# A change to a kernel

A Trainium2 kernel in Tile for eight cores. Each change is traced through the code before it is run; then its result is given, and at the end why.

## The inputs

From the reference program:

~~~python
D_MODEL = 1024
BATCH = 1
SEQ = 1024
DEPTH = 1
N_BRANCH = 3
A_WIDTH = D_MODEL
A_GROUPS = 4
A_CHUNK = 128
B_HEADS = 8
B_HEAD_DIM = 64
B_WIDTH = B_HEADS * B_HEAD_DIM
Q_BLOCK = 128
C_HEADS = 8
C_HEAD_DIM = 64
C_WIDTH = C_HEADS * C_HEAD_DIM
C_DECAY_LORA = 64
C_AAA_LORA = 64
C_MV_LORA = 32
C_GATE_LORA = 128
C_GN_EPS = 64e-5
D_FF = ((8 * D_MODEL // 3 + 255) // 256) * 256
A_COLS = 2 * A_WIDTH
B_COLS = 3 * B_WIDTH + B_HEADS
C_COLS = 3 * C_WIDTH + C_DECAY_LORA + C_AAA_LORA + C_GATE_LORA
G_COLS = N_BRANCH * D_MODEL
IN_COLS = A_COLS + B_COLS + C_COLS + G_COLS
IN_SPLITS = (A_COLS, A_COLS + B_COLS, A_COLS + B_COLS + C_COLS)
B_SPLITS = (B_WIDTH, 2 * B_WIDTH, 3 * B_WIDTH)
C_SPLITS = (C_WIDTH, 2 * C_WIDTH, 3 * C_WIDTH, 3 * C_WIDTH + C_DECAY_LORA,
            3 * C_WIDTH + C_DECAY_LORA + C_AAA_LORA)
NORM_EPS = 1e-6
LN_EPS = 1e-5
kernel_name = 'hybrid_gated_gmlp_fox_rwkv7'
_first_inputs = setup_float32
_narrow_inputs = setup_float32
~~~

The reference program's inputs, by name, type and shape, before any split over the cores:

~~~text
x: bfloat16 [1, 1024, 1024]
norm_mix: bfloat16 [1, 1024]
w_in: bfloat16 [1, 1024, 8456]
gate_bias: bfloat16 [1, 3, 1024]
a_ln_g: bfloat16 [1, 1024]
a_ln_b: bfloat16 [1, 1024]
a_w_s: bfloat16 [1, 4, 128, 128]
a_b_s: bfloat16 [1, 4, 128]
b_f_bias: bfloat16 [1, 8]
c_mu: bfloat16 [1, 1792]
c_w0: bfloat16 [1, 512]
c_w_up: bfloat16 [1, 64, 512]
c_a0: bfloat16 [1, 512]
c_a_up: bfloat16 [1, 64, 512]
c_g_up: bfloat16 [1, 128, 512]
c_k_k: bfloat16 [1, 512]
c_k_a: bfloat16 [1, 512]
c_r_k: bfloat16 [1, 8, 64]
c_lnx_g: bfloat16 [1, 512]
c_lnx_b: bfloat16 [1, 512]
c_v0: bfloat16 [0, 512]
c_v_down: bfloat16 [0, 512, 32]
c_v_up: bfloat16 [0, 32, 512]
p_a: bfloat16 [1, 1024, 1024]
p_b: bfloat16 [1, 512, 1024]
p_c: bfloat16 [1, 512, 1024]
w_out: bfloat16 [1, 1024, 1024]
norm_ffn: bfloat16 [1, 1024]
w_gate_up: bfloat16 [1, 1024, 5632]
w_down: bfloat16 [1, 2816, 1024]
norm_final: bfloat16 [1024]
~~~

## The kernel

This version passes the check below. Parts that the changes do not touch are left out, as marked.

~~~python
import contextlib
import numpy as np
import ml_dtypes
import concourse.bass as bass
from concourse import mybir
BF = mybir.dt.bfloat16
F32 = mybir.dt.float32
AF = mybir.ActivationFunctionType
ALU = mybir.AluOpType
AX = ("core_a", "core_b", "hbm")
GRP = [list(range(8))]
B0, C0, G0 = 2048, 3592, 5384
# ... lines 13 to 45 left out
    return np.concatenate(arrs, axis=1).astype(ml_dtypes.bfloat16), off
def kernel(tc, ins, outs):
    nc = tc.nc
    V, S, G, T, DQ = nc.vector, nc.scalar, nc.gpsimd, nc.tensor, nc.sync
# ... lines 50 to 52 left out
    SYNC = mybir.DependencyInfo(mybir.DependencyClass.Sync, mybir.DependencyReason.DATA)
    def act(out, in_, f, **kw):
        return S.activation(out, in_, f, **kw)
    def after(a, b):
        tc.add_manual_dep(a.ins, b.ins.name, NOSYNC, reason="table order")
    with contextlib.ExitStack() as es:
# ... lines 59 to 62 left out
        p1 = s1.enter_context(tc.sbuf_pool(name="p1", bufs=1))
        s0 = es.enter_context(contextlib.ExitStack())
        p0 = s0.enter_context(tc.sbuf_pool(name="p0", bufs=1, side="right"))
        pid = DQ.partition_id()
        def bank(dt=F32, tag="cr"):
            return ps.tile([128, 512 if dt == F32 else 1024], dt, tag=tag, name=tag, bufs={"cr": 3, "sb": 2, "fl": 1, "nt": 2}[tag])
        def fbank(dt=F32):
            return bank(dt, "fl")
        def nbank(dt=F32):
            return bank(dt, "nt")
        C = cp.tile([128, tab.shape[1]], BF, name="ctab_s")
        def cst(k):
            o, n = off[k]
            return C[:, o:o + n]
# ... lines 77 to 79 left out
        rx_u = cp.tile([128, 8, 128], BF, name="rx_u")
        rx_v = cp.tile([128, 8, 128], BF, name="rx_v")
        rx_g = cp.tile([128, 8, 384], BF, name="rx_g")
        rx_yb = cp.tile([128, 8, 64], BF, name="rx_yb")
        rx_yc = cp.tile([64, 8, 128], BF, name="rx_yc")
        asT = cp.tile([128, 512], BF, name="asT")
        vec = cp.tile([128, 40], F32, name="vec")
        vom = cp.tile([128, 40], F32, name="vom")
        vhf = cp.tile([128, 40], F32, name="vhf")
        sc = cp.tile([128, 8], F32, name="sc")
        up = cp.tile([128, 8, 128], BF, name="up")
        vp = cp.tile([128, 8, 128], BF, name="vp")
        gp = cp.tile([128, 8, 384], BF, name="gp", tag="gp")
        payb = cp.tile([128, 8, 64], BF, name="payb")
        payc = cp.tile([64, 1024], BF, name="payc")
        xT = p0.tile([128, 8, 1024], BF, name="xT")
        Wlo = p0.tile([128, 8, 256], BF, name="Wlo")
        WF = p0.tile([128, 8, 1], BF, name="WF")
        W5 = p0.tile([128, 8, 320], BF, name="W5")
        WU = p0.tile([128, 8, 704], BF, name="WU")
        wup = p1.tile([128, 64], BF, name="wup")
        gupw = p1.tile([128, 64], BF, name="gupw")
        stg = p1.tile([40, 128], BF, name="stg")
        fbt = p1.tile([1, 1], BF, name="fbt")
        bsr = p1.tile([1, 512], BF, name="bsr")
        win = ins["w_in"][0].rearrange("(k p) n -> p k n", p=128)
        x = ins["x"][0]
        DQ.dma_start(out=C[:, 0:128], in_=tabd[:, 0:128])
        stga = p1.tile([10, 128], BF, name="stga")
        DQ.dma_start(out=stga[0:8, :], in_=ins["norm_mix"][0].rearrange("(k p) -> k p", p=128))
        DQ.dma_start(out=stga[8:10, :], in_=ins["c_mu"][0, 1536:1792].rearrange("(k p) -> k p", p=128))
        xtags = ["ar", "bmat", "kmat", "R1", "WZ"]
        xin = []
        for i in range(8):
            xin.append(p1.tile([128, 1024], BF, tag=xtags[i % 5], name="xin"))
        for i in range(4):
            DQ.dma_start(out=xin[i][:], in_=x[i * 128:(i + 1) * 128, :])
        DQ.dma_start(out=xo[:], in_=x[bass.ds(pid * 128, 128), :])
        for i in range(4, 8):
            xl = DQ.dma_start(out=xin[i][:], in_=x[i * 128:(i + 1) * 128, :])
        after(DQ.dma_start(out=Wlo[:], in_=win[:, :, C0 + 1536:C0 + 1792]), xl)
        for j, o in enumerate((C0 + 512, C0, C0 + 1024, B0, B0 + 512)):
            DQ.dma_start(out=W5[:, :, j * 64:(j + 1) * 64], in_=win[:, :, bass.ds(pid * 64 + o, 64)])
            if j == 1:
                cmu3 = ins["c_mu"][0, 0:1536].rearrange("(r j) -> r j", r=3)[:, bass.ds(pid * 64, 64)]
                DQ.dma_start(out=stg[7:10, :].rearrange("o (a j) -> o a j", a=2), in_=cmu3[:, None, :].to_broadcast([3, 2, 64]))
                DQ.dma_start(out=stg[10:13, :], in_=ins["gate_bias"][0].rearrange("b (k p) -> (b k) p", p=128)[bass.ds(pid * 3, 3), :])
                DQ.dma_start(out=WF[:], in_=win[:, :, bass.ds(pid + (B0 + 1536), 1)])
                DQ.dma_start(out=wup[0:64, :], in_=ins["c_w_up"][0])
                DQ.dma_start(out=wup[64:128, :], in_=ins["c_a_up"][0])
        DQ.dma_start(out=C[:, 128:], in_=tabd[:, 128:])
# ... lines 131 to 139 stand in the diff
        V.memset(sc[:, 2:3], 0.5 * float(np.log(65536.0)))
        V.memset(sc[:, 3:4], -0.5)
        V.memset(sc[:, 4:5], 1.0)
        eps6, epsg, kkb, mhalf, one1 = (sc[:, i:i + 1] for i in range(5))
        def rpow(dst, src, eps):
            G.tensor_scalar(out=dst, in0=src, scalar1=eps, scalar2=None, op0=ALU.add)
            G.tensor_tensor(out=dst, in0=dst, in1=mhalf, op=ALU.pow)
        for j, k in enumerate(("c_k_k", "c_w0", "c_a0", "c_k_a", "c_lnx_g", "c_lnx_b")):
            G.dma_start(out=stg[j:1 + j, :].rearrange("o (a j) -> o a j", a=2), in_=ins[k][0:1, None, :].to_broadcast([1, 2, 64]))
        G.dma_start(out=stg[6:7, :].rearrange("o (a j) -> o a j", a=2), in_=ins["c_r_k"][0][0:1, None, :].to_broadcast([1, 2, 64]))
        G.dma_start(out=stg[13:21, :], in_=ins["norm_ffn"][0].rearrange("(k p) -> k p", p=128))
        G.dma_start(out=fbt[:], in_=ins["b_f_bias"][0:1, :])
        G.dma_start(out=bsr[:], in_=ins["a_b_s"][0].rearrange("g t -> (g t)")[None, :])
        gm = cp.tile([128, 8], F32, name="gm")
        vn_ = ["kk", "w0", "a0", "ka", "lxg", "lxb", "rk", "mur", "muk", "muv"]
        ix = {n: 10 + i for i, n in enumerate(vn_)}
        def vc(n, t=vec):
            return t[:, ix[n]:ix[n] + 1]
        gffn = vec[:, 23:31]
        def sl(h):
            return slice(64 * h, 64 * h + 64)
        def cs(g):
            return slice(64 * g, 64 * g + 64)
        def v3(t, b=64):
            return t[:].rearrange("p (a b) -> p a b", b=b)
# ... lines 165 to 176 left out
            j = p1.tile([128, 1024], BF, tag="prT", name="sqa", bufs=2)
            act(j[:], xs[i][:], AF.Square, accum_out=ssx[:, i:i + 1])
        def sq_v(i):
            j = p1.tile([128, 1024], BF, tag="pr", name="sqv", bufs=2)
# ... lines 181 to 184 left out
        def scale(i, e=None):
# ... lines 186 to 194 left out
        def evac(h, k, e):
            src = pts[h][k // 2][:, (k % 2) * 512:(k % 2) * 512 + 512]
            dst = xT[:, k, h * 512:h * 512 + 512]
# ... lines 198 to 201 left out
        def hs_mm(j):
            p = bank()
            for k in range(8):
                for h in range(2):
                    T.matmul(p[sl(h), :], W5[:, k, j * 64:(j + 1) * 64], xT[:, k, h * 512:h * 512 + 512], start=(k == 0), stop=(k == 7))
            return p
        def hs_a(t, p, mu):
            act(t[:], p[:], AF.Copy, scale=vc(mu, vom))
        def hs_v(t, p, mu):
            V.scalar_tensor_tensor(out=t[:, 1:512], in0=p[:, 0:511], scalar=vc(mu), in1=t[:, 1:512], op0=ALU.mult, op1=ALU.add)
            V.scalar_tensor_tensor(out=t[64:128, 0:1], in0=p[0:64, 511:512], scalar=vc(mu)[0:64, :], in1=t[64:128, 0:1], op0=ALU.mult, op1=ALU.add)
        kT, rT, vT = t1("kT"), t1("rT"), t1("vT")
        kks, kkr, kkT = t1("kks"), t1("kkr"), t1("kkT")
        kn8 = p1.tile([128, 8], F32, name="kn8")
        rn8 = p1.tile([128, 8], BF, name="rn8")
# ... lines 217 to 220 left out
        fn = p1.tile([128, 8], F32, name="fn")
        fw = p1.tile([128, 40], F32, name="fw")
        fx = p1.tile([128, 8], F32, name="fx")
# ... lines 224 to 226 left out
        lop = p1.tile([128, 2, 129], BF, name="lop")
        lall = p1.tile([128, 8, 258], BF, name="lall", tag="lall")
        qa = p1.tile([128, 1024], BF, name="qa")
        ka = p1.tile([128, 1024], BF, name="ka")
        la4 = lall[:].rearrange("p r (a b) -> p r a b", a=2)
        l1, l2 = la4[:, :, 0, 0:128], la4[:, :, 1, 0:128]
        G.memset(qa[64:67, :], 1.0)
        mupf = p1.tile([128, 256], F32, name="mupf")
# ... lines 235 to 242 left out
        bulk = []
        def ld_bulk(out, in_):
            d = DQ.dma_start(out=out, in_=in_)
            prev = bulk[0] if len(bulk) < 4 else bulk[-3]
            tc.add_manual_dep(d.ins, prev.ins.name, SYNC, reason="few loads in flight")
            bulk.append(d)
        def a2a(dst, src):
            with tc.collective(replica_groups=GRP, shared_outs=[dst], sems=1) as cc:
                (recv,) = cc.sems
                cc.remote_dma_broadcast_einops(dst, src, remote_sem=recv, rearrange="R p S f -> S p R f")
                cc.wait_inc(recv, 16, acquire=[dst])
        def m4(n):
            return cst(n)[:, None, :].to_broadcast([128, 4, 128])
        def mh(n):
            return cst(n)[:, None, :].to_broadcast([128, 4, 64])
        def cA(s):
            return slice(256 * s, 256 * s + 256)
        def gA(s):
            return slice(4 * s, 4 * s + 4)
        ET = mybir.EngineType
        wgu = ins["w_gate_up"][0].rearrange("(k p) n -> p k n", p=128)
        gus = []
        def load_gu(j, pool, tag):
            t = pool.tile([128, 8, 2, 512], BF, name="gu", tag=tag)
            w = 512 if j < 5 else 256
            for s_ in range(2):
                for k in range(0, 8, 4):
# ... lines 270 to 275 stand in the diff
        for i in range(6):
            T.matmul(pwm[:], wm[:, 0:128], wm[:], start=True, stop=True)
        pva = bank(BF)
        T.transpose(pva[:, 0:10], stga[:, :], idt[0:10, 0:10])
        for i in range(8):
            T.matmul(pwm[:], wm[:, 0:128], wm[:], start=True, stop=True)
        V.tensor_copy(vec[:, 0:10], pva[:, 0:10])
        V.tensor_scalar(out=vom[:, 8:10], in0=vec[:, 8:10], scalar1=-1.0, scalar2=1.0, op0=ALU.mult, op1=ALU.add)
        V.tensor_scalar(out=gm[:], in0=vec[:, 0:8], scalar1=32.0, scalar2=None, op0=ALU.mult)
# ... lines 285 to 288 left out
        scale(0)
        scale(1)
# ... lines 291 to 307 left out
        scale(4)
        scale(5)
        scale(6)
        pt = bank(BF, "sb")
        for k in range(8):
            T.transpose(pt[:, k * 128:(k + 1) * 128], xh[4][:, k * 128:(k + 1) * 128], idt)
        sq_a(8)
        trans(5, 1, 0)
        trans(6, 1, 1)
# ... lines 317 to 323 stand in the diff
        scale(7)
        scale(8)
        pl_ = bank(F32, "sb")
        for i in range(2):
            for k in range(8):
                T.matmul(pl_[:, i * 128:(i + 1) * 128], Wlo[:, k, i * 128:(i + 1) * 128], xoT[:, k, :], start=(k == 0), stop=(k == 7))
        trans(7, 1, 2)
        trans(8, 1, 3)
# ... lines 332 to 523 stand in the diff
        for t_, n_, o_, m_ in ((pa_w, "p_a", 0, 8), (pbc_w, "p_b", 0, 4), (pbc_w, "p_c", 4, 4), (wo_w, "w_out", 0, 8)):
            for k in range(0, m_, 2):
                ld_bulk(t_[:, o_ + k:o_ + k + 2, :], ins[n_][0].rearrange("(k p) n -> p k n", p=128)[:, k:k + 2, :])
        lng = cp.tile([128, 1024], BF, name="lng")
        lnb = cp.tile([128, 1024], BF, name="lnb")
        nfin = cp.tile([128, 1024], BF, name="nfin")
        ld_bulk(lng[:], ins["a_ln_g"][0:1, :].to_broadcast([128, 1024]))
        ld_bulk(lnb[:], ins["a_ln_b"][0:1, :].to_broadcast([128, 1024]))
        ld_bulk(nfin[:], ins["norm_final"][None, :].to_broadcast([128, 1024]))
        l1v = lall[:].rearrange("p (h s q) c -> p h s q c", h=2, s=2)[:, :, :, :, 0:128]
        pa_, pw = fbank(), bank(F32, "sb")
        for h in range(2):
            T.matmul(pa_[sl(h), :], wup[64:128, :], l1[64:128, 4 * h:4 * h + 4, :], start=True, stop=True)
        for s in range(2):
# ... lines 538 to 562 stand in the diff
            for h in range(2):
                T.matmul(pk[sl(h), c * 128:(c + 1) * 128], rn8[:, 2 * c + h:2 * c + h + 1].to_broadcast([128, 64]), idt, start=True, stop=True)
        pv_ = hs_mm(2)
        for s in range(2):
            V.tensor_tensor(out=kkT[:, cA(s)], in0=kkr[:, cA(s)], in1=pk[:, cA(s)], op=ALU.mult)
# ... lines 568 to 575 stand in the diff
        def chunkmm(lt, dst, mask, s):
            p = bank()
            for g in range(4):
                for h in range(2):
                    T.matmul(p[sl(h), g * 128:(g + 1) * 128], lt[sl(h), cs(s * 4 + g)], ar[sl(h), s * 4 + g, :], start=True, stop=True)
            V.tensor_tensor(out=dst[:, gA(s), :], in0=v3(p, 128), in1=m4(mask), op=ALU.mult)
        TT = p1.tile([128, 8, 64], BF, tag="TT", name="TT", bufs=2)
        Tm = p1.tile([128, 8, 64], BF, tag="Tm", name="Tm", bufs=2)
        for s in range(2):
            p = bank()
            for g in range(4):
                for h in range(2):
                    T.matmul(p[sl(h), cs(g)], ar[sl(h), s * 4 + g, 0:64], bT[sl(h), cs(s * 4 + g)], start=True, stop=True)
            chunkmm(bT, bmat, "mbcn", s)
            V.tensor_tensor(out=Tm[:, gA(s)], in0=v3(p)[:, 0:4], in1=mh("ml1"), op=ALU.mult)
            V.tensor_tensor(out=Tm[:, gA(s)], in0=Tm[:, gA(s)], in1=mh("identh"), op=ALU.add)
            V.tensor_tensor(out=TT[:, gA(s)], in0=bmat[:, gA(s), 0:64], in1=mh("mt0"), op=ALU.mult)
            V.tensor_tensor(out=TT[:, gA(s)], in0=TT[:, gA(s)], in1=mh("identh"), op=ALU.add)
            G.tensor_tensor(out=BL[0][:, gA(s)], in0=bmat[:, gA(s), 0:64], in1=mh("mt1"), op=ALU.mult)
            fill(0.5)
        for l in range(2, 6):
# ... lines 597 to 602 stand in the diff
                for (src, dst, sc_) in ((lambda h, g: ar[sl(h), g, 0:64], R1[:, :, 0:64], 1.0), (lambda h, g: bT[sl(h), cs(g)], nat["b"][:], -0.5)):
                    p = bank(BF, "sb")
                    for h, g in HG:
                        T.transpose(p[sl(h), cs(g)], src(h, g), idt[sl(h), sl(h)])
                    yield 0.27
                    act(dst, p[:, 0:512].rearrange("p (a b) -> p a b", b=64), AF.Copy, scale=sc_)
            vcT = t1("vcT", tag="vcT")
            pvc = bank(F32, "sb")
            T.matmul(pvc[:], cst("cen"), vT[:], start=True, stop=True)
            yield 0.27
            act(vcT[:], pvc[:], AF.Copy)
            for s in range(2):
                p = bank(F32, "sb")
                for g in range(4):
                    for h in range(2):
                        T.matmul(p[sl(h), g * 128:(g + 1) * 128], kaT[sl(h), cs(s * 4 + g)], ar[sl(h), s * 4 + g, :], start=True, stop=True)
                yield 0.3
                V.tensor_tensor(out=kmat[:, gA(s), :], in0=v3(p, 128), in1=m4("mbc"), op=ALU.mult)
            for (src, dst) in ((vcT, nat["v"]), (kaT, nat["k"])):
                p = bank(BF, "sb")
                for h, g in HG:
                    T.transpose(p[sl(h), cs(g)], src[sl(h), cs(g)], idt[sl(h), sl(h)])
                yield 0.27
                act(dst[:], p[:, 0:512].rearrange("p (a b) -> p a b", b=64), AF.Copy)
            p = bank(F32, "sb")
            for h, g in HG:
# ... lines 629 to 645 stand in the diff
            act(gT[:], pg[:], AF.Copy)
            V.scalar_tensor_tensor(out=bon[:], in0=bon[:], scalar=vc("lxb"), in1=gT[:], op0=ALU.add, op1=ALU.mult)
# ... lines 648 to 654 stand in the diff
                for h in range(2):
                    gg = q * 4 + g
                    T.matmul(dst[sl(h), cs(g)], lf[sl(h), gg, :], rf[sl(h), gg, :], start=first, stop=first or g == 3)
        def evq(q, dst, src):
            if q == 0:
                V.tensor_copy(dst, src)
            else:
                act(dst, src, AF.Copy)
        def pq4(p):
            return p[:, 0:256].rearrange("p (a b) -> p a b", b=64)
        for l in range(5):
            X = p1.tile([128, 8, 64], BF, tag="X", name="X", bufs=2)
            TTn = p1.tile([128, 8, 64], BF, tag="TT", name="TT", bufs=2)
            Tn = p1.tile([128, 8, 64], BF, tag="Tm", name="Tm", bufs=2) if l < 4 else None
            for q in range(2):
                pX = bank()
                for h in range(2):
# ... lines 672 to 678 stand in the diff
                    half_mm(pM, TT, X, q, True)
                    evq(q, Tn[:, gA(q), :], pq4(pM))
            for q in range(2):
# ... lines 682 to 691 stand in the diff
            for g in range(4):
                for h in range(2):
                    T.matmul(p[sl(h), g * 128:(g + 1) * 128], TT[sl(h), gg * 4 + g, :], R1[sl(h), gg * 4 + g, :], start=True, stop=True)
            evq(gg, WZ[:, gg * 4:gg * 4 + 4, :], v3(p, 128))
        fill(0.6)
        MT = p1.tile([128, 8, 64], BF, name="MT", tag="ath")
        QT = p1.tile([128, 8, 64], BF, name="QT", tag="kkT")
        Nx = p1.tile([128, 8, 128], F32, name="Nx", tag="lall")
        St = p1.tile([128, 8, 128], BF, name="St", tag="F1")
        Se = p1.tile([128, 64], BF, name="Se")
        G.memset(Nx[:, :, 64:128], 0.0)
        pM, pN, pQ = bank(), bank(), bank()
        for h in range(2):
            T.matmul(pM[sl(h), :], idt[sl(h), sl(h)], idh[sl(h), None, :].to_broadcast([64, 8, 64]), start=True, stop=False)
        for h, g in HG:
            T.matmul(pM[sl(h), cs(g)], WZ[sl(h), g, 0:64], nat["b"][sl(h), g, :], start=False, stop=(g == 7))
# ... lines 708 to 712 left out
        V.tensor_tensor(out=Nx[:, :, 0:64], in0=v3(pN), in1=eL[:, :, None].to_broadcast([128, 8, 64]), op=ALU.mult)
# ... lines 714 to 720 left out
        py, pz = bank(), bank(F32, "sb")
        for g in range(8):
            p = bank()
            for h in range(2):
                if g < 7 or h == 0:
                    T.matmul(p[sl(h), 0:128], MT[sl(h), g, :], St[sl(h), g, :], start=True, stop=True)
            if g < 7:
                V.scalar_tensor_tensor(out=St[:, g + 1, :], in0=p[:, 0:128], scalar=eL[:, g:g + 1], in1=Nx[:, g, :], op0=ALU.mult, op1=ALU.add)
            else:
                V.scalar_tensor_tensor(out=Se[64:128, :], in0=p[0:64, 0:64], scalar=eL[0:64, g:g + 1], in1=Nx[0:64, g, 0:64], op0=ALU.mult, op1=ALU.add)
            if g == 0:
                for i, (h, g_) in enumerate(HG):
                    T.matmul(py[sl(h), cs(g_)], nat["v"][sl(h), g_, :], kmat[sl(h), g_, 64:128], start=(i < 2), stop=False)
            elif g == 1:
                for i, (h, g_) in enumerate(HG):
                    T.matmul(py[sl(h), cs(g_)], WZ[sl(h), g_, 64:128], bmat[sl(h), g_, 64:128], start=False, stop=False)
# ... lines 737 to 747 stand in the diff
        pvv = bank()
        T.matmul(pvv[:], cst("bones"), ysq[:], start=True, stop=True)
        yr = t1("yr", dt=F32, tag="F2")
        yd = t1("yd", tag="kf")
        act(yr[:], pvv[:], AF.Ln, scale=1.0 / 64, bias=epsg)
        act(yr[:], yr[:], AF.Exp, scale=-0.5)
        V.tensor_tensor(out=yd[:], in0=py[:], in1=gT[:], op=ALU.mult)
        fill(2.0)
        V.tensor_tensor(out=yd[:], in0=yd[:], in1=yr[:], op=ALU.mult)
        for h in range(2):
            V.tensor_tensor(out=payc[:, h * 512:h * 512 + 512], in0=yd[sl(h), :], in1=bon[sl(h), :], op=ALU.add)
        a2a(rx_yc[:], payc[:].rearrange("p (s f) -> p s f", f=128))
        drain(nst)
        drain(ast)
        gup = gup[0]
        V.tensor_tensor(out=v3(asT, 128), in0=v3(asT, 128), in1=m4("mup"), op=ALU.mult)
# ... lines 764 to 771 left out
        V.tensor_scalar(out=vn[:], in0=rv, scalar1=mv[:, 0:1], scalar2=mv[:, 3:4], op0=ALU.subtract, op1=ALU.mult)
        V.tensor_tensor(out=vn[:], in0=vn[:], in1=lng[:], op=ALU.mult)
        V.tensor_tensor(out=vn[:], in0=vn[:], in1=lnb[:], op=ALU.add)
# ... lines 775 to 815 left out
        p2 = es.enter_context(tc.sbuf_pool(name="p2", bufs=1, reuse_waits="tile"))
# ... lines 817 to 845 left out
        V.tensor_scalar(out=h2[:], in0=x1[:], scalar1=r2, scalar2=None, op0=ALU.mult)
# ... lines 847 to 858 left out
        for j in range(6):
            nb = 4 if j < 5 else 2
# ... lines 861 to 880 left out
        V.scalar_tensor_tensor(out=ob[:], in0=x1[:], scalar=r3, in1=nfin[:], op0=ALU.mult, op1=ALU.mult)
        every = pl.tile([128, 8, 1024], BF, name="every", tag="wa")
        with tc.collective(replica_groups=GRP, shared_outs=[every[:]], sems=1) as cc:
            (recv,) = cc.sems
            cc.remote_dma_broadcast_einops(every[:], ob[:], remote_sem=recv, repeat="R p f -> S p R f")
            cc.wait_inc(recv, 16, acquire=[every[:]])
        DQ.dma_start(out=outs[0][0].rearrange("(r p) f -> p r f", p=128), in_=every[:])
~~~

## The check

Each version is built for the chip and then run in the instruction-level simulator with its race detector on. The run must end, and the outputs must be finite and agree with the reference within bounds. A version can fail by a data race, a semaphore race, a deadlock, NaN or inf, wrong values, a read of memory that it has not written, or a refusal by the build. The simulator fills memory that was never written with NaN and refuses most reads of bytes that still belong to an earlier tile. Tile gives a tile its slot at its first write; tiles of one tag take their slots in the order in which the code first writes them, while other ready work may be reordered; a deadlock over slots is found when the kernel is built.

## Change 1, to the kernel above

~~~diff
--- before.py
+++ after.py
@@ -131,9 +131,6 @@
         DQ.dma_start(out=gupw[:], in_=ins["c_g_up"][0])
         DQ.dma_start(out=WU[:, :, 512:640], in_=win[:, :, bass.ds(pid * 128 + 1024, 128)])
         DQ.dma_start(out=WU[:, :, 640:704], in_=win[:, :, bass.ds(pid * 64 + (B0 + 1024), 64)])
-        DQ.dma_start(out=WU[:, :, 0:128], in_=win[:, :, bass.ds(pid * 128, 128)])
-        DQ.dma_start(out=WU[:, :, 128:512], in_=win[:, :, bass.ds(pid * 384 + G0, 384)])
-        DQ.dma_start_transpose(out=asT[:, None, :], in_=ins["a_w_s"][0].rearrange("g t s -> (g t) s"))
         idt = cst("ident")
         V.memset(sc[:, 0:1], 1024e-6)
         V.memset(sc[:, 1:2], 64e-5)
@@ -270,6 +267,190 @@
                     ld_bulk(t[:, k:k + 4, s_, 0:w], wgu[:, k:k + 4, 2816 * s_ + j * 512:2816 * s_ + j * 512 + w])
             gus.append(t)
         es.enter_context(tc.manual_schedule(engines={ET.PE, ET.Activation, ET.DVE, ET.Pool}))
+        side, main = [], []
+        turn = [0]
+        def fill(us):
+            while us > 0 and (side or main):
+                turn[0] ^= 1
+                q = side if side and (turn[0] or not main) else main
+                try:
+                    us -= next(q[0])
+                except StopIteration:
+                    q.pop(0)
+        def drain(g):
+            while g in side or g in main:
+                q = side if g in side else main
+                if q is main and side:
+                    fill(0.01)
+                    continue
+                try:
+                    next(q[0])
+                except StopIteration:
+                    q.pop(0)
+        def natural():
+            todo = []
+            acc = [0.0]
+            def tick(c):
+                acc[0] += c
+                if acc[0] > 0.35:
+                    acc[0] = 0.0
+                    if todo:
+                        todo.pop(0)[1]()
+                return c
+            def flush(j):
+                while todo and todo[0][0] <= j:
+                    todo.pop(0)[1]()
+            def gelu(j, dst, p, n):
+                sqt = p1.tile([128, 4, 128], BF, name="gsq", bufs=2)
+                tht = p1.tile([128, 4, 128], BF, name="gth", bufs=2)
+                sq, th = sqt[:, 0:n, :], tht[:, 0:n, :]
+                todo.append((j, lambda: act(sq, p, AF.Square, scale=0.044715 ** 0.5)))
+                todo.append((j, lambda: V.scalar_tensor_tensor(out=sq, in0=sq, scalar=1.0, in1=p, op0=ALU.add, op1=ALU.mult)))
+                todo.append((j, lambda: act(th, sq, AF.Tanh, scale=(2.0 / np.pi) ** 0.5)))
+                todo.append((j, lambda: V.scalar_tensor_tensor(out=dst, in0=th, scalar=1.0, in1=p, op0=ALU.add, op1=ALU.mult)))
+            j = 0
+            for h in range(2):
+                hs = slice(h * 512, h * 512 + 512)
+                p = nbank()
+                for k in range(8):
+                    T.matmul(p[:], W5[:, k, 192:320], xT[:, k, hs], start=(k == 0), stop=(k == 7))
+                    yield tick(0.264)
+                def ev(p=p, hs=hs):
+                    act(qa[0:64, hs], p[0:64, :], AF.Copy, scale=0.125)
+                    act(ka[0:64, hs], p[64:128, :], AF.Copy)
+                todo.append((j, ev))
+                j += 1
+            vnat = p1.tile([128, 8, 64], BF, name="vnat", tag="vnat")
+            box2.append(vnat)
+            for q in range(4):
+                flush(j - 2)
+                p = nbank()
+                pq = p[:, 0:384].rearrange("p (a b) -> p a b", b=192)
+                for i in range(2):
+                    t = q * 2 + i
+                    for k in range(8):
+                        T.matmul(pq[:, i, :], xT[:, k, t * 128:(t + 1) * 128], WU[:, k, 512:704], start=(k == 0), stop=(k == 7))
+                        yield tick(0.1)
+                todo.append((j, lambda q=q, pq=pq: act(vnat[:, q * 2:q * 2 + 2, :], pq[:, :, 128:192], AF.Copy)))
+                gelu(j, vp[:, 2 * q:2 * q + 2, :], pq[:, :, 0:128], 2)
+                if q == 3:
+                    todo.append((j, lambda: a2a(rx_v[:], vp[:])))
+                j += 1
+            for b in range(4):
+                for h in range(2):
+                    hs = slice(h * 512, h * 512 + 512)
+                    flush(j - 2)
+                    p = nbank()
+                    for k in range(8):
+                        T.matmul(p[:], WU[:, k, b * 128:(b + 1) * 128], xT[:, k, hs], start=(k == 0), stop=(k == 7))
+                        yield tick(0.264)
+                    if b == 0:
+                        gelu(j, up[:, 4 * h:4 * h + 4, :], v3(p, 128), 4)
+                        if h == 1:
+                            todo.append((j, lambda: a2a(rx_u[:], up[:])))
+                    else:
+                        todo.append((j, lambda b=b, h=h, p=p: act(gp[:, 4 * h:4 * h + 4, (b - 1) * 128:b * 128], v3(p, 128), AF.Tanh, scale=0.5, bias=vhf[:, 19 + b:20 + b])))
+                        if b == 3 and h == 1:
+                            todo.append((j, lambda: a2a(rx_g[:], gp[:])))
+                    j += 1
+            flush(j)
+            pf = nbank()
+            for t in range(8):
+                for k in range(8):
+                    T.matmul(pf[:, t:t + 1], xT[:, k, t * 128:(t + 1) * 128], WF[:, k, :], start=(k == 0), stop=False)
+                T.matmul(pf[:, t:t + 1], cst("ones")[0:1, :], fbt[:], start=False, stop=True)
+                yield 0.25
+            V.tensor_copy(fn[:], pf[:, 0:8])
+            s0.close()
+            gup.append(es.enter_context(tc.sbuf_pool(name="gup", bufs=2, side="right", reuse_waits="tile")))
+            load_gu(0, gup[0], "gu")
+            load_gu(1, gup[0], "gu")
+        gup, box2 = [], []
+        def attention():
+            S.preload_act_table_set("natural_log_exp_and_others")
+            act(fw[:, 0:8], fn[:], AF.Abs)
+            act(fw[:, 0:8], fw[:, 0:8], AF.Exp, scale=-1.0)
+            act(fw[:, 0:8], fw[:, 0:8], AF.Ln, bias=one1)
+            act(mupf[:, 0:128], cst("mup"), AF.Copy)
+            yield 0.3
+            V.scalar_tensor_tensor(out=fw[:, 8:16], in0=fn[:], scalar=0.0, in1=fw[:, 0:8], op0=ALU.min, op1=ALU.subtract)
+            V.tensor_tensor_scan(fx[:, 1:8], one1.to_broadcast([128, 7]), fw[:, 8:15], 0.0, op0=ALU.mult, op1=ALU.add)
+            pc_ = fbank()
+            T.matmul(pc_[:, 0:8], mupf[:, 0:128], fw[:, 8:16], start=True, stop=False)
+            T.matmul(pc_[:, 0:8], mupf[:, 128:256], fx[:], start=False, stop=True)
+            yield 0.3
+            c3n = p1.tile([128, 8, 4], BF, name="c3n")
+            V.tensor_scalar(out=fw[:, 16:24], in0=pc_[:, 0:8], scalar1=-1.0, scalar2=None, op0=ALU.mult)
+            for i in range(3):
+                V.tensor_copy(c3n[:, :, i], fw[:, 16:24])
+                if i < 2:
+                    V.tensor_tensor(out=fw[:, 16:24], in0=fw[:, 16:24], in1=c3n[:, :, i], op=ALU.subtract)
+            yield 0.5
+            for h in range(2):
+                p = nbank()
+                for i in range(4):
+                    T.matmul(p[64:67, i * 128:(i + 1) * 128], c3n[:, 4 * h + i, 0:3], idt, start=True, stop=True)
+                yield 0.3
+                act(ka[64:67, h * 512:h * 512 + 512], p[64:67, :], AF.Copy)
+            sts, prs, pbs = {}, {}, {}
+            vnat = box2[0]
+            for i in range(9):
+                nk = (i + 1) * 128
+                nb = (nk + 511) // 512
+                if i < 8:
+                    st = p1.tile([128, 8], F32, name="st", bufs=4)
+                    sts[i] = st
+                    pbk = []
+                    for b in range(nb):
+                        w = min(512, nk - b * 512)
+                        p = bank(F32, "sb" if i % 2 else "nt")
+                        lastb = b == nb - 1
+                        T.matmul(p[:, 0:w], qa[0:67, i * 128:(i + 1) * 128], ka[0:67, b * 512:b * 512 + w], start=True, stop=not lastb)
+                        if lastb:
+                            T.matmul(p[:, w - 128:w], idt, cst("mneg"), start=False, stop=True)
+                        pbk.append((p, w))
+                        yield 0.264
+                    pbs[i] = pbk
+                if i > 0:
+                    j = i - 1
+                    ptp = fbank(BF)
+                    prj = prs.pop(j)
+                    for b in range(j + 1):
+                        T.transpose(ptp[:, b * 128:(b + 1) * 128], prj[:, b * 128:(b + 1) * 128], idt)
+                        if b % 4 == 3:
+                            yield 0.264
+                if i < 8:
+                    for b in range(nb):
+                        p, w = pbk[b]
+                        V.tensor_reduce(out=st[:, b:b + 1], in_=p[:, 0:w], axis=mybir.AxisListType.X, op=ALU.max, negate=True)
+                    if nb == 2:
+                        V.tensor_tensor(out=st[:, 0:1], in0=st[:, 0:1], in1=st[:, 1:2], op=ALU.min)
+                if i > 0:
+                    prT = p1.tile([128, 1024], BF, name="prT", bufs=2)
+                    if j % 2:
+                        act(prT[:, 0:(j + 1) * 128], ptp[:, 0:(j + 1) * 128], AF.Copy)
+                    else:
+                        V.tensor_copy(prT[:, 0:(j + 1) * 128], ptp[:, 0:(j + 1) * 128])
+                yield 0.3
+                if i < 8:
+                    pr = p1.tile([128, 1024], BF, name="pr", bufs=2)
+                    prs[i] = pr
+                    for b in range(nb):
+                        p, w = pbk[b]
+                        act(pr[:, b * 512:b * 512 + w], p[:, 0:w], AF.Exp, bias=st[:, 0:1], accum_out=st[:, 3 + b:4 + b])
+                if i > 0:
+                    po = pbs.pop(j)[0][0]
+                    for b in range(j + 1):
+                        T.matmul(po[:, 0:64], prT[:, b * 128:(b + 1) * 128], vnat[:, b, :], start=(b == 0), stop=(b == j))
+                    sj = sts.pop(j)
+                    if j >= 4:
+                        V.tensor_tensor(out=sj[:, 3:4], in0=sj[:, 3:4], in1=sj[:, 4:5], op=ALU.add)
+                    V.reciprocal(sj[:, 5:6], sj[:, 3:4])
+                    yield 0.3
+                    act(payb[:, j, :], po[:, 0:64], AF.Copy, scale=sj[:, 5:6])
+            a2a(rx_yb[:], payb[:])
+        nst, ast = natural(), attention()
+        main += [nst, ast]
         S.preload_act_table_set("natural_log_exp_and_others")
         V.memset(fx[:, 0:1], 0.0)
         pwm = fbank()
@@ -317,7 +498,6 @@
         for k in (2, 3):
             evac(0, k, "v")
         rstd(7, 9)
-        S.preload_act_table_set("exp_and_others")
         for k in range(4, 8):
             evac(0, k, "a")
         V.tensor_tensor(out=xoT[:], in0=pt[:].rearrange("p (a b) -> p a b", b=128), in1=gm[:, :, None].to_broadcast([128, 8, 128]), op=ALU.mult)
@@ -332,192 +512,42 @@
         for i in range(2):
             mu, om = vec[:, 8 + i:9 + i], vom[:, 8 + i:9 + i]
             pi = pl_[:, i * 128:(i + 1) * 128]
-            act(lop[:, i, 0:128], pi, AF.Copy, scale=om)
-            act(lop[:, i, 128:129], pi[:, 127:128], AF.Copy, scale=mu)
+            V.tensor_scalar(out=lop[:, i, 0:128], in0=pi, scalar1=om, scalar2=None, op0=ALU.mult)
+            V.tensor_scalar(out=lop[:, i, 128:129], in0=pi[:, 127:128], scalar1=mu, scalar2=None, op0=ALU.mult)
             V.scalar_tensor_tensor(out=lop[:, i, 1:128], in0=pi[:, 0:127], scalar=mu, in1=lop[:, i, 1:128], op0=ALU.mult, op1=ALU.add)
         with tc.collective(replica_groups=GRP, shared_outs=[lall[:]], sems=1) as cc:
             (recv,) = cc.sems
             cc.remote_dma_broadcast_einops(lall[:], lop[:].rearrange("p a b -> p (a b)"), remote_sem=recv, repeat="R p f -> S p R f")
             cc.wait_inc(recv, 16, acquire=[lall[:]])
-        pf = nbank()
-        def fmm(t):
-            for k in range(8):
-                T.matmul(pf[:, t:t + 1], xT[:, k, t * 128:(t + 1) * 128], WF[:, k, :], start=(k == 0), stop=False)
-            T.matmul(pf[:, t:t + 1], cst("ones")[0:1, :], fbt[:], start=False, stop=True)
         pv = bank(BF, "sb")
         T.transpose(pv[:, 0:21], stg[0:21, :], idt[0:21, 0:21])
-        for t in range(4):
-            fmm(t)
+        fill(2.1)
         for k in range(8):
             evac(1, k, "a" if k % 2 else "v")
+        S.preload_act_table_set("exp_and_others")
         V.tensor_copy(vec[:, 10:31], pv[:, 0:21])
         V.tensor_scalar(out=vom[:, 10:31], in0=vec[:, 10:31], scalar1=-1.0, scalar2=1.0, op0=ALU.mult, op1=ALU.add)
         V.tensor_scalar(out=vhf[:, 10:31], in0=vec[:, 10:31], scalar1=0.5, scalar2=None, op0=ALU.mult)
         V.tensor_scalar(out=kfb[:], in0=vc("ka", vhf), scalar1=-1.0, scalar2=1.0, op0=ALU.mult, op1=ALU.add)
-        for t in range(4, 8):
-            fmm(t)
-        V.tensor_copy(fn[:], pf[:, 0:8])
-        streams = []
-        def fill(us):
-            while us > 0 and streams:
-                try:
-                    us -= next(streams[0])
-                except StopIteration:
-                    streams.pop(0)
-        def drain(g):
-            while g in streams:
-                fill(0.01)
-        def gelu2(dst, p, n):
-            sqt = p1.tile([128, 4, 128], BF, name="gsq", bufs=2)
-            sq = sqt[:, 0:n, :]
-            act(sq, p, AF.Square, scale=0.044715 ** 0.5)
-            V.scalar_tensor_tensor(out=sq, in0=sq, scalar=1.0, in1=p, op0=ALU.add, op1=ALU.mult)
-            tht = p1.tile([128, 4, 128], BF, name="gth", bufs=2)
-            th = tht[:, 0:n, :]
-            act(th, sq, AF.Tanh, scale=(2.0 / np.pi) ** 0.5)
-            V.scalar_tensor_tensor(out=dst, in0=th, scalar=1.0, in1=p, op0=ALU.add, op1=ALU.mult)
-        def natural():
-            pend = []
-            def step(e):
-                if pend:
-                    pend.pop()()
-                pend.append(e)
-            for h in range(2):
-                hs = slice(h * 512, h * 512 + 512)
-                p = nbank()
-                for k in range(8):
-                    T.matmul(p[:], W5[:, k, 192:320], xT[:, k, hs], start=(k == 0), stop=(k == 7))
-                    yield 0.264
-                def ev(p=p, hs=hs):
-                    act(qa[0:64, hs], p[0:64, :], AF.Copy, scale=0.125)
-                    act(ka[0:64, hs], p[64:128, :], AF.Copy)
-                step(ev)
-            vnat = p1.tile([128, 8, 64], BF, name="vnat", tag="vnat")
-            box2.append(vnat)
-            for q in range(4):
-                p = nbank()
-                pq = p[:, 0:384].rearrange("p (a b) -> p a b", b=192)
-                for i in range(2):
-                    t = q * 2 + i
-                    for k in range(8):
-                        T.matmul(pq[:, i, :], xT[:, k, t * 128:(t + 1) * 128], WU[:, k, 512:704], start=(k == 0), stop=(k == 7))
-                        yield 0.1
-                def ev(q=q, pq=pq):
-                    gelu2(vp[:, 2 * q:2 * q + 2, :], pq[:, :, 0:128], 2)
-                    act(vnat[:, q * 2:q * 2 + 2, :], pq[:, :, 128:192], AF.Copy)
-                    if q == 3:
-                        a2a(rx_v[:], vp[:])
-                step(ev)
-            for b in range(4):
-                for h in range(2):
-                    hs = slice(h * 512, h * 512 + 512)
-                    p = nbank()
-                    for k in range(8):
-                        T.matmul(p[:], WU[:, k, b * 128:(b + 1) * 128], xT[:, k, hs], start=(k == 0), stop=(k == 7))
-                        yield 0.264
-                    def ev(b=b, h=h, p=p):
-                        if b == 0:
-                            gelu2(up[:, 4 * h:4 * h + 4, :], v3(p, 128), 4)
-                            if h == 1:
-                                a2a(rx_u[:], up[:])
-                        else:
-                            act(gp[:, 4 * h:4 * h + 4, (b - 1) * 128:b * 128], v3(p, 128), AF.Tanh, scale=0.5, bias=vhf[:, 19 + b:20 + b])
-                            if b == 3 and h == 1:
-                                a2a(rx_g[:], gp[:])
-                    step(ev)
-            step(None)
-            s0.close()
-            gup.append(es.enter_context(tc.sbuf_pool(name="gup", bufs=2, side="right", reuse_waits="tile")))
-            load_gu(0, gup[0], "gu")
-            load_gu(1, gup[0], "gu")
-        gup, box2 = [], []
-        def attention():
-            S.preload_act_table_set("natural_log_exp_and_others")
-            act(fw[:, 0:8], fn[:], AF.Abs)
-            act(fw[:, 0:8], fw[:, 0:8], AF.Exp, scale=-1.0)
-            act(fw[:, 0:8], fw[:, 0:8], AF.Ln, bias=one1)
-            V.scalar_tensor_tensor(out=fw[:, 8:16], in0=fn[:], scalar=0.0, in1=fw[:, 0:8], op0=ALU.min, op1=ALU.subtract)
-            V.tensor_tensor_scan(fx[:, 1:8], one1.to_broadcast([128, 7]), fw[:, 8:15], 0.0, op0=ALU.mult, op1=ALU.add)
-            act(mupf[:, 0:128], cst("mup"), AF.Copy)
-            pc_ = fbank()
-            T.matmul(pc_[:, 0:8], mupf[:, 0:128], fw[:, 8:16], start=True, stop=False)
-            T.matmul(pc_[:, 0:8], mupf[:, 128:256], fx[:], start=False, stop=True)
-            yield 0.1
-            c3n = p1.tile([128, 8, 4], BF, name="c3n")
-            V.tensor_scalar(out=fw[:, 16:24], in0=pc_[:, 0:8], scalar1=-1.0, scalar2=None, op0=ALU.mult)
-            for i in range(3):
-                V.tensor_copy(c3n[:, :, i], fw[:, 16:24])
-                if i < 2:
-                    V.tensor_tensor(out=fw[:, 16:24], in0=fw[:, 16:24], in1=c3n[:, :, i], op=ALU.subtract)
-            yield 0.3
-            for h in range(2):
-                p = nbank()
-                for i in range(4):
-                    T.matmul(p[64:67, i * 128:(i + 1) * 128], c3n[:, 4 * h + i, 0:3], idt, start=True, stop=True)
-                yield 0.3
-                act(ka[64:67, h * 512:h * 512 + 512], p[64:67, :], AF.Copy)
-            sts, prs, prTs = {}, {}, {}
-            vnat = box2[0]
-            def scores(i):
-                nk = (i + 1) * 128
-                nb = (nk + 511) // 512
-                st = p1.tile([128, 8], F32, name="st", bufs=4)
-                sts[i] = st
-                pbk = []
-                for b in range(nb):
-                    w = min(512, nk - b * 512)
-                    p = bank(F32, "sb")
-                    lastb = b == nb - 1
-                    T.matmul(p[:, 0:w], qa[0:67, i * 128:(i + 1) * 128], ka[0:67, b * 512:b * 512 + w], start=True, stop=not lastb)
-                    if lastb:
-                        T.matmul(p[:, w - 128:w], idt, cst("mneg"), start=False, stop=True)
-                    pbk.append((p, w))
-                yield 0.264 * nb
-                for b in range(nb):
-                    p, w = pbk[b]
-                    V.tensor_reduce(out=st[:, b:b + 1], in_=p[:, 0:w], axis=mybir.AxisListType.X, op=ALU.max, negate=True)
-                if nb == 2:
-                    V.tensor_tensor(out=st[:, 0:1], in0=st[:, 0:1], in1=st[:, 1:2], op=ALU.min)
-                pr = p1.tile([128, 1024], BF, name="pr", bufs=2)
-                prs[i] = pr
-                for b in range(nb):
-                    p, w = pbk[b]
-                    act(pr[:, b * 512:b * 512 + w], p[:, 0:w], AF.Exp, bias=st[:, 0:1], accum_out=st[:, 3 + b:4 + b])
-                if nb == 2:
-                    V.tensor_tensor(out=st[:, 3:4], in0=st[:, 3:4], in1=st[:, 4:5], op=ALU.add)
-                V.reciprocal(st[:, 5:6], st[:, 3:4])
-            def probs(i):
-                nk = (i + 1) * 128
-                ptp = fbank(BF)
-                pr = prs.pop(i)
-                for b in range(i + 1):
-                    T.transpose(ptp[:, b * 128:(b + 1) * 128], pr[:, b * 128:(b + 1) * 128], idt)
-                    yield 0.066
-                prT = p1.tile([128, 1024], BF, name="prT", bufs=2)
-                prTs[i] = prT
-                V.tensor_copy(prT[:, 0:nk], ptp[:, 0:nk])
-            def outp(i):
-                po = nbank()
-                prT = prTs.pop(i)
-                for b in range(i + 1):
-                    T.matmul(po[:, 0:64], prT[:, b * 128:(b + 1) * 128], vnat[:, b, :], start=(b == 0), stop=(b == i))
-                    yield 0.033
-                act(payb[:, i, :], po[:, 0:64], AF.Copy, scale=sts.pop(i)[:, 5:6])
-            for i in range(10):
-                if i < 8:
-                    yield from scores(i)
-                if 0 <= i - 1 < 8:
-                    yield from probs(i - 1)
-                if i >= 2:
-                    yield from outp(i - 2)
-            a2a(rx_yb[:], payb[:])
-        nst = natural()
-        ast = attention()
-        streams += [nst, ast]
         pk_ = hs_mm(0)
         hs_a(kT, pk_, "muk")
-        fill(1.0)
+        hs_v(kT, pk_, "muk")
+        pr_ = hs_mm(1)
+        hs_a(rT, pr_, "mur")
+        V.tensor_scalar(out=kkr[:], in0=kT[:], scalar1=vc("kk"), scalar2=None, op0=ALU.mult)
+        V.tensor_tensor(out=kks[:], in0=kkr[:], in1=kkr[:], op=ALU.mult)
+        pkt, pk = bank(F32, "sb"), bank()
+        for c in range(4):
+            T.matmul(pkt[:, 2 * c:2 * c + 2], kks[:, c * 128:(c + 1) * 128], cst("bones")[:, 0::64], start=True, stop=True)
+        V.tensor_scalar(out=kn8[:], in0=pkt[:, 0:8], scalar1=1e-24, scalar2=None, op0=ALU.max)
+        hs_v(rT, pr_, "mur")
+        for s in range(2):
+            G.tensor_tensor(out=rn8[:, 4 * s:4 * s + 4], in0=kn8[:, 4 * s:4 * s + 4], in1=mhalf.to_broadcast([128, 4]), op=ALU.pow)
         bulk.append(V.tensor_tensor(out=la4[:, 1:8, :, 0], in0=la4[:, 1:8, :, 0], in1=la4[:, 0:7, :, 128], op=ALU.add))
+        ld_bulk(WU[:, :, 0:128], win[:, :, bass.ds(pid * 128, 128)])
+        ld_bulk(WU[:, :, 128:512], win[:, :, bass.ds(pid * 384 + G0, 384)])
+        tr_ = DQ.dma_start_transpose(out=asT[:, None, :], in_=ins["a_w_s"][0].rearrange("g t s -> (g t) s"))
+        tc.add_manual_dep(tr_.ins, bulk[0].ins.name, SYNC, reason="few loads in flight")
         pa_w = pl.tile([128, 8, 1024], BF, name="pa_w", tag="wa")
         pbc_w = pl.tile([128, 8, 1024], BF, name="pbc_w", tag="wbc")
         wo_w = pl.tile([128, 8, 1024], BF, name="wo_w", tag="wo")
@@ -538,25 +568,15 @@
             act(l1v[0:64, :, s], l1v[0:64, :, s], AF.Tanh)
             for h in range(2):
                 T.matmul(pw[sl(h), cA(s)], wup[0:64, :], l1v[0:64, h, s], start=True, stop=True)
-        hs_v(kT, pk_, "muk")
-        V.tensor_scalar(out=kkr[:], in0=kT[:], scalar1=vc("kk"), scalar2=None, op0=ALU.mult)
-        V.tensor_tensor(out=kks[:], in0=kkr[:], in1=kkr[:], op=ALU.mult)
         for s in range(2):
             act(ld[:, cA(s)], pw[:, cA(s)], AF.Tanh, scale=0.5, bias=vc("w0", vhf))
         act(ath[:], pa_[:], AF.Tanh, scale=0.5, bias=vc("a0", vhf))
-        pkt, pk = bank(F32, "sb"), bank()
-        for c in range(4):
-            T.matmul(pkt[:, 2 * c:2 * c + 2], kks[:, c * 128:(c + 1) * 128], cst("bones")[:, 0::64], start=True, stop=True)
-        V.tensor_scalar(out=kn8[:], in0=pkt[:, 0:8], scalar1=1e-24, scalar2=None, op0=ALU.max)
-        G.tensor_tensor(out=rn8[:], in0=kn8[:], in1=mhalf.to_broadcast([128, 8]), op=ALU.pow)
-        pr_ = hs_mm(1)
         act(kf[:], ath[:], AF.Identity, scale=vc("ka", vhf), bias=kfb[:])
         for s in range(2):
             V.tensor_scalar(out=ld[:, cA(s)], in0=ld[:, cA(s)], scalar1=-0.5 * EM05, scalar2=-0.5 * EM05, op0=ALU.mult, op1=ALU.add)
             V.tensor_tensor_scan(cc_[:, cA(s)], smask[:, cA(s)], ld[:, cA(s)], 0.0, op0=ALU.mult, op1=ALU.add)
             act(e2[:, cA(s)], cc_[:, cA(s)], AF.Exp, scale=-1.0)
             act(e3[:, gA(s), 1:65], v3(cc_)[:, gA(s)], AF.Exp)
-        hs_a(rT, pr_, "mur")
         act(eL[:], v3(cc_)[:, :, 63], AF.Exp)
         G.tensor_tensor(out=kp[:], in0=kT[:], in1=kf[:], op=ALU.mult)
         for c in range(4):
@@ -568,8 +588,6 @@
             V.scalar_tensor_tensor(out=bpos[:, cA(s)], in0=ath[:, cA(s)], scalar=1.0, in1=kkT[:, cA(s)], op0=ALU.add, op1=ALU.mult)
             V.tensor_tensor(out=bT[:, cA(s)], in0=bpos[:, cA(s)], in1=e2[:, cA(s)], op=ALU.mult)
             V.tensor_tensor(out=ar[:, gA(s), 0:64], in0=v3(kkT)[:, gA(s)], in1=e3[:, gA(s), 0:64], op=ALU.mult)
-            if s == 0:
-                hs_v(rT, pr_, "mur")
             V.tensor_tensor(out=ar[:, gA(s), 64:128], in0=v3(rT)[:, gA(s)], in1=e3[:, gA(s), 1:65], op=ALU.mult)
         hs_a(vT, pv_, "muv")
         fill(2.0)
@@ -597,6 +615,9 @@
             G.tensor_tensor(out=BL[l - 1][:], in0=bmat[:, :, 0:64], in1=cst("mt%d" % l)[:, None, :].to_broadcast([128, 8, 64]), op=ALU.mult)
         box = []
         def rside():
+            l2t = p1.tile([128, 8, 128], BF, name="l2t", tag="F4")
+            box.append(l2t)
+            act(l2t[:], l2, AF.Tanh, scale=0.5)
             V.tensor_tensor(out=kaT[:], in0=kp[:], in1=e2[:], op=ALU.mult)
             hs_v(vT, pv_, "muv")
             for s_ in (1,):
@@ -629,17 +650,18 @@
                 T.matmul(p[sl(h), cs(g)], kmat[sl(h), g, 0:64], nat["v"][sl(h), g, :], start=True, stop=True)
             yield 0.27
             act(R1[:, :, 64:128], v3(p), AF.Copy)
-            act(l2, l2, AF.Tanh, scale=0.5)
+        def rside2():
             rkk = t1("rkk", tag="kks")
             V.scalar_tensor_tensor(out=rkk[:], in0=rT[:], scalar=vc("rk"), in1=kp[:], op0=ALU.mult, op1=ALU.mult)
             pb_ = bank(F32, "sb")
             T.matmul(pb_[:], cst("bones"), rkk[:], start=True, stop=True)
             yield 0.27
-            V.tensor_scalar(out=l2, in0=l2, scalar1=0.5, scalar2=0.5, op0=ALU.mult, op1=ALU.add)
+            l2t = box[0]
+            V.tensor_scalar(out=l2t[:], in0=l2t[:], scalar1=0.5, scalar2=0.5, op0=ALU.mult, op1=ALU.add)
             V.tensor_tensor(out=bon[:], in0=pb_[:], in1=vT[:], op=ALU.mult)
             pg = bank(F32, "sb")
             for h in range(2):
-                T.matmul(pg[sl(h), :], gupw[:], l2[:, 4 * h:4 * h + 4, :], start=True, stop=True)
+                T.matmul(pg[sl(h), :], gupw[:], l2t[:, 4 * h:4 * h + 4, :], start=True, stop=True)
             yield 0.27
             gT = t1("gT", tag="e2")
             box.append(gT)
@@ -648,7 +670,7 @@
             V.tensor_scalar(out=gT[:], in0=gT[:], scalar1=vc("lxg"), scalar2=None, op0=ALU.mult)
         bon = t1("bon", tag="kkr")
         rst = rside()
-        streams.insert(0, rst)
+        side.append(rst)
         idq = idh[:, None, :].to_broadcast([128, 4, 64])
         def half_mm(dst, lf, rf, q, first):
             for g in range(4):
@@ -672,7 +694,7 @@
                     T.matmul(pX[sl(h), 0:256], idt[sl(h), sl(h)], idq[sl(h)], start=True, stop=False)
                 half_mm(pX, BL[l], Tm, q, False)
                 evq(q, X[:, gA(q), :], pq4(pX))
-            fill(0.5)
+            fill(0.8)
             if l < 4:
                 for q in range(2):
                     pM = bank()
@@ -682,10 +704,11 @@
                 pT = bank()
                 half_mm(pT, X, TT, q, True)
                 evq(q, TTn[:, gA(q), :], pq4(pT))
-            fill(0.5)
+            fill(0.8)
             TT, Tm = TTn, Tn
         drain(rst)
-        gT = box[0]
+        rst2 = rside2()
+        side.append(rst2)
         WZ = p1.tile([128, 8, 128], BF, name="WZ", tag="WZ")
         for gg in range(2):
             p = bank()
@@ -737,11 +760,13 @@
             for h in range(2):
                 T.matmul(py[sl(h), cs(g)], St[sl(h), g, 0:64], QT[sl(h), g, :], start=False, stop=(g == 7 and h == 0))
             T.matmul(pz[64:128, cs(g)], St[64:128, g, 64:128], QT[64:128, g, :], start=True, stop=True)
-            fill(0.35)
+            fill(0.5)
         Zt = t1("Zt", tag="vcT")
         act(Zt[64:128, :], pz[64:128, :], AF.Copy)
         T.matmul(py[64:128, :], Se[64:128, :], Zt[64:128, :], start=False, stop=True)
         fill(0.6)
+        drain(rst2)
+        gT = box[1]
         drain(nst)
         ysq = t1("ysq", tag="kks")
         act(ysq[:], py[:], AF.Square)
~~~

### Trace

1. Hunks, in order.
 - Setup: the `WU[:, :, 0:128]`, `WU[:, :, 128:512]` and `asT` loads leave it.
 - New `fill`/`drain` over `side`, `main`; `natural` with a deferred `todo`; `attention` as one loop over tags nt, sb, fl. All stand earlier in the code.
 - The `exp_and_others` preload moves down.
 - `lop` is written by VectorE; `fmm` goes; `fill(2.1)` comes in.
 - kT, rT, kkr, kks, kn8, rn8 move ahead of the `bulk` seed; WU and asT loads follow the seed.
 - `rside` gets `l2t` (tag F4) and splits into `rside`, `rside2`; fills grow; `gT = box[1]`.

2. PSUM total: `{"cr": 3, "sb": 2, "fl": 1, "nt": 2}` is 8 banks, unchanged. PE, Activation, DVE and Pool run in code order under `manual_schedule`. A deadlock therefore needs a slot whose release sits behind something that waits on the blocked write.

3. `fill(2.1)` comes before `evac(1, ...)`. Does `natural` read the second half of xT too soon? `side` is empty, so `main[0]` is nst. Seven yields of 0.264 leave 0.252; the eighth ends the fill. Exactly the eight matmuls of h=0 are issued, on `xT[:, k, 0:512]`, written by the `evac(0, ...)` lines above. h=1 starts at the ninth call, after all `evac(1, k, ...)`. The removed `pf = nbank()` also wrote one nt bank at this point, so the nt demand there is the same.

4. nt rotation in `natural`. Tiles j=0,1 take both slots. At q=0, j=2, `flush(j - 2)` runs all `todo` entries of j=0, so `ev` has been issued before the third bank is written. At b=0,h=0, j=6, the flush covers j<=4; at the last, j=13, j<=11. `flush(j)` with j=14 empties the list before `pf`. Each tile takes the slot of j-2, whose readers are already issued. The lambdas bind `sq, th, p, dst` per `gelu` call, and the others through defaults, so no late binding. gsq and gth have two buffers and the four gelu steps of one j run in order.

5. `pf`: start=True at k=0 of each column t clears the bank's bits, by the Trainium skill's page on PSUM, but data stays and column t-1 has already had its `stop=True` matmul. The groups are sequential, so no partial sum is lost. `fn` is copied before attention reads it.

6. WU now arrives late. First reader of columns 0:512 is b=0, after 4.2+6.4=10.6 us of fill. Fills traced before the new `ld_bulk(WU...)` lines: only 2.1. So the write precedes the read in code and the dependency is tracked. Columns 512:704 keep their early loads. The loads wait on `bulk[0]`, a VectorE add that waits on lall; nothing before lall needs those columns. `ld_bulk` sees a list of length 1, then 2, and uses `bulk[0]`, as wanted. `s0.close()` is traced after the last WU, W5 and WF readers; `hs_mm(2)` is far above it, provided nst has not finished, which step 8 counts.

7. asT transpose: its reader `m4("mup")` comes after `drain(ast)`. It now waits for the lall wait, and transposes against remote sends are serialised by the framework. No new unordered access is visible on the core.

8. Does attention ever overlap `rside` or `rside2`? Both hold sb banks across yields, and odd trips of 5 and 7 want both sb banks; a main-code ACT evacuation between could then close a cycle. `main` serves only `q[0]`, so attention needs nst done: 4.2+6.4+16.9+2.0=29.5 us. Printed fills to `drain(rst2)`: 2.1+2.0+1.0+10*0.8+0.6+8*0.5+0.6=18.3, shared with `side`, plus small overshoots of up to 0.3 each over about 24 fills. Even with 7 us of overshoot that is about 25, less the roughly 3 us spent on `side`; natural is still running. `drain(rst)` with rst in `side` steps only side. So attention starts after `drain(nst)`, with `pz` already read by Zt.

9. Attention alone. Trip 0: nt, one bank. Trip 4: both nt banks; trip 2's bank was last read by `act(payb[:, 2, ...])` in trip 3, earlier in code. Trip 5 likewise on sb after trip 4. Trip 8: only j=7, `po` in `pbs.pop(7)`. `po` overwrites the score bank after the Exp of trip j, ordered as same-tile accesses. ptp (fl) of trip i waits on the prT copy of trip i-1, issued before. Sums: j>=4 adds st columns 3 and 4, matching nb=2 from nk=640. Values hold.

10. The moved RWKV block: `vec`, `vom` are copied before `hs_a(kT...)`; kkr reads kT after `hs_v`; `pkt` (sb) follows pv and pl_, both read earlier; rn8 in two halves of 4 columns covers 0:8 before the `pk` matmuls. cr: pk_ and pr_ are read in full before pk and pv_ need more than three. `pv_` stays until `rside`'s `hs_v`; the l=0 pX pair takes the other two, and `fill(0.8)` makes at least one side step since a main step is at most 0.264. So pv_ is freed before pM. `lop` on VectorE has one PSUM input and fp32 scalars: legal.

11. `rside2`: pb_ is issued in `fill(0.6)`, pz takes the other sb slot at g=0, then `V.tensor_tensor(out=bon...)` frees pb_ before pg's matmul. If pg comes first, pz takes pb_'s freed slot. No cycle. rkk (tag kks) is read before `drain(rst2)`, and ysq comes after. Nx (tag lall) needs l2 read: `act(l2t[:], l2, ...)` stands in `rside`, drained before Nx; `rside2` reads only l2t. `box[0]` is l2t, `box[1]` gT, fetched after `drain(rst2)`.

12. F4's earlier tile and the tags of kp and rT stand in left-out lines. Of the likely F4 candidates, ld, cc_ and e3 have their last printed reads before `side.append(rst)`; nothing printed shows a conflict with F1, ath, kkT.

13. Tables: `yr` uses Ln with no preload just before it; by the Trainium skill's ScalarE page a load is placed before every activation that needs one.

14. Weighing: riskiest are the sb sharing, closed by `main` serving nst first and by both drains, and l2 outliving lall, closed by the copy into l2t. No fault follows from the printed lines; a pass is forecast, with the unseen tags the main remaining doubt.

Verdict before the run: it passes the check (chance of passing: 73 in 100).

### Result

The version passed the check.

## Why change 1 passed

A near version deadlocked:

~~~text
concourse.bass_interp.DeadlockException: Deadlock detected!
Tile Nx_1239 (needed by I-1297, InstTensorTensor from kernel.py::733) is waiting for a slot of tag 'lall' of pool 'p1' (bufs=1); all of that tag's slots are held by lall_223.
If the tiles on a line above must be live at the same time, raise bufs= for their tag or give some of them another tag.
Core 0, ins I-1298, InstMemset from kernel.py::734 deadlocked waiting for instruction I-1297, InstTensorTensor from kernel.py::733 to start in instruction I-1298
Core 0, ins I-1299, InstTensorCopy from kernel.py::735 deadlocked waiting for instruction I-1298, InstMemset from kernel.py::734 to complete in instruction I-1299
[cut]
~~~

From that version to this one:

~~~diff
--- before.py
+++ after.py
@@ -616,4 +616,7 @@
         box = []
         def rside():
+            l2t = p1.tile([128, 8, 128], BF, name="l2t", tag="F4")
+            box.append(l2t)
+            act(l2t[:], l2, AF.Tanh, scale=0.5)
             V.tensor_tensor(out=kaT[:], in0=kp[:], in1=e2[:], op=ALU.mult)
             hs_v(vT, pv_, "muv")
@@ -649,5 +652,4 @@
             act(R1[:, :, 64:128], v3(p), AF.Copy)
         def rside2():
-            act(l2, l2, AF.Tanh, scale=0.5)
             rkk = t1("rkk", tag="kks")
             V.scalar_tensor_tensor(out=rkk[:], in0=rT[:], scalar=vc("rk"), in1=kp[:], op0=ALU.mult, op1=ALU.mult)
@@ -655,9 +657,10 @@
             T.matmul(pb_[:], cst("bones"), rkk[:], start=True, stop=True)
             yield 0.27
-            V.tensor_scalar(out=l2, in0=l2, scalar1=0.5, scalar2=0.5, op0=ALU.mult, op1=ALU.add)
+            l2t = box[0]
+            V.tensor_scalar(out=l2t[:], in0=l2t[:], scalar1=0.5, scalar2=0.5, op0=ALU.mult, op1=ALU.add)
             V.tensor_tensor(out=bon[:], in0=pb_[:], in1=vT[:], op=ALU.mult)
             pg = bank(F32, "sb")
             for h in range(2):
-                T.matmul(pg[sl(h), :], gupw[:], l2[:, 4 * h:4 * h + 4, :], start=True, stop=True)
+                T.matmul(pg[sl(h), :], gupw[:], l2t[:, 4 * h:4 * h + 4, :], start=True, stop=True)
             yield 0.27
             gT = t1("gT", tag="e2")
@@ -764,5 +767,5 @@
         fill(0.6)
         drain(rst2)
-        gT = box[0]
+        gT = box[1]
         drain(nst)
         ysq = t1("ysq", tag="kks")
~~~

The easiest place to break was the one-slot tag `lall`. `Nx` takes that tag, so every reader of `l2`, a view of `lall`, must be issued before the first write of `Nx`. DVE, Pool, PE and Activation run in code order under `manual_schedule`, so a reader queued behind that write can never free the slot.

In this version the last read is `act(l2t[:], l2, AF.Tanh, scale=0.5)` in `rside`. `drain(rst)` exhausts that generator before `Nx`. `rside2` touches only `l2t`.

The near version kept `act(l2, l2, ...)`, the `tensor_scalar` on `l2` and the `pg` matmul in `rside2`. The last two follow its first `yield 0.27`. Of the printed fills only `fill(0.6)` steps `rside2` before `Nx`, and if a main step of 0.264 goes first, only one side step fits. The other `l2` users are then issued by `fill(0.5)`, behind `Nx`. The message says so: `Nx_1239`, needed by I-1297, waits for tag `lall`, whose slots "are held by lall_223". I-1297 is likely `V.tensor_tensor(out=Nx[:, :, 0:64], ...)`; the message does not name the late reader.

In the earlier passing kernel all `l2` uses stood in `rside`, before `drain(rst)`. The rule comes from the message and the stated slot behaviour.

On a chip. No chip run of this version is shown, and a pass in the simulator leaves that open.

The trace in hindsight. The forecast was right. Step 11 decided it: it names `lall` as the slot of `Nx`, puts the last `l2` read in `rside`, and places the drain before `Nx`.

Recounted: natural yields 29.5 us, the printed fills sum to 18.3 over 24 calls, and eight steps fit in `fill(2.1)`.

Step 12 rested on left-out lines and a guess about tag F4; the pass settles that `l2t` finds its slot. Step 8 counted printed fills only; the pass settles that no slot cycle arises in the simulated build.

To carry over. When a side generator is split so that part of it runs later, list the tiles the later part still reads and check that no single-slot tag of theirs is first rewritten, on an in-order engine, before those reads are issued.
